# A change to a kernel

A Trainium2 kernel in raw Bass. Each change is traced through the code before it is run; then its result is given, and at the end why.

## The inputs

From the reference program:

~~~python
D_MODEL = 1024
BATCH = 1
SEQ = 1024
DEPTH = 1
CTX_LEN = 256
GRID_W = 64
N_MIXERS = 4
GROUP_WIDTH = D_MODEL // N_MIXERS
HEAD_DIM = 64
N_HEADS = GROUP_WIDTH // HEAD_DIM
CHUNK = 64
CONV_K = 3
GLA_GATE_RANK = 16
GLA_GATE_NORM = 16.0
RWKV_DECAY_RANK = 32
RWKV_A_RANK = 32
RWKV_G_RANK = 64
RWKV_GN_EPS = 64e-5
SSM_STATE = 128
SSM_GROUPS = 2
SSM_HPG = N_HEADS // SSM_GROUPS
SSM_XBC = GROUP_WIDTH + 2 * SSM_GROUPS * SSM_STATE
N_EXPERTS = 64
TOP_K = 8
EXPERT_DIM = 256
SHARED_DIM = 256
ROUTED_SCALE = 2.5
MOE_BLOCK = 128
RMS_EPS = 1e-6
IN_SPLITS = (
    GROUP_WIDTH, GROUP_WIDTH, GROUP_WIDTH, GROUP_WIDTH, GLA_GATE_RANK, GLA_GATE_RANK,
    GROUP_WIDTH, GROUP_WIDTH, GROUP_WIDTH, RWKV_DECAY_RANK, RWKV_DECAY_RANK, RWKV_A_RANK, RWKV_G_RANK,
    GROUP_WIDTH, SSM_XBC, N_HEADS, N_HEADS,
    3 * GROUP_WIDTH, GROUP_WIDTH, N_HEADS, N_HEADS, N_HEADS, N_HEADS,
)
IN_WIDTH = sum(IN_SPLITS)
kernel_name = "hymba_style_bidir_hybrid_moe_block"
~~~

The reference program's inputs, by name, type and shape:

~~~text
x: float32 [1, 1024, 1024]
c: float32 [1, 1024]
ctx: float32 [1, 256, 1024]
c_ctx: float32 [1024]
norm1_g: float32 [1, 1024]
norm2_g: float32 [1, 1024]
w_mod: float32 [1, 1024, 6144]
b_mod: float32 [1, 6144]
w_in: float32 [1, 1024, 4056]
w_out: float32 [1, 1024, 1024]
gla_gate_w2: float32 [1, 2, 16, 256]
gla_gate_b: float32 [1, 2, 256]
gla_norm_g: float32 [1, 256]
rwkv_w_w2: float32 [1, 2, 32, 256]
rwkv_w0: float32 [1, 2, 256]
rwkv_a_w2: float32 [1, 32, 256]
rwkv_a0: float32 [1, 256]
rwkv_g_w2: float32 [1, 64, 256]
rwkv_k_k: float32 [1, 256]
rwkv_k_a: float32 [1, 256]
rwkv_r_k: float32 [1, 4, 64]
rwkv_ln_g: float32 [1, 256]
rwkv_ln_b: float32 [1, 256]
ssm_conv_w: float32 [1, 3, 3, 768]
ssm_conv_b: float32 [1, 768]
ssm_A_log: float32 [1, 2, 4]
ssm_dt_bias: float32 [1, 2, 4]
ssm_D: float32 [1, 4]
ssm_norm_g: float32 [1, 256]
dn_conv_w: float32 [1, 3, 3, 768]
dn_A_log: float32 [1, 2, 4]
dn_dt_bias: float32 [1, 2, 4]
dn_norm_g: float32 [1, 256]
router_w: float32 [1, 1024, 64]
router_bias: float32 [1, 64]
exp_w_gate: float32 [1, 64, 1024, 256]
exp_w_up: float32 [1, 64, 1024, 256]
exp_w_down: float32 [1, 64, 256, 1024]
sh_w_gate: float32 [1, 1024, 256]
sh_w_up: float32 [1, 1024, 256]
sh_w_down: float32 [1, 256, 1024]
final_norm_g: float32 [1024]
~~~

## The kernel

This version passes the check below. Parts that the changes do not touch are left out, as marked.

~~~python
import concourse.bass as bass
from concourse import mybir
from contextlib import ExitStack
F32 = mybir.dt.float32
I32 = mybir.dt.int32
U32 = mybir.dt.uint32
ALU = mybir.AluOpType
ACT = mybir.ActivationFunctionType
AX = mybir.AxisListType
P = 128
D = 1024
KC = D // P
SEQ, CTX = 1024, 256
XT, CT = SEQ // P, CTX // P
NT = XT + CT
TOK = NT * P
GW = 256
NH, HD = 4, 64
# ... lines 19 to 31 left out
B_R, B_WL, B_GL = 1056, 1824, 1920
# ... lines 33 to 36 left out
        self.arena, self.at = arena, at
    def take(self, *shape):
        n = 1
        for s in shape:
            n *= s
        view = self.arena[:, self.at:self.at + n]
        self.at += n
        assert self.at <= self.arena.shape[1], ("SBUF is full", self.at)
        if len(shape) == 2:
            view = view.rearrange("p (a b) -> p a b", a=shape[0])
        elif len(shape) == 3:
            view = view.rearrange("p (a b c) -> p a b c", a=shape[0], b=shape[1])
        elif len(shape) == 4:
            view = view.rearrange("p (a b c d) -> p a b c d", a=shape[0], b=shape[1], c=shape[2])
        return view
# ... lines 52 to 57 left out
        self.eng, self.sem, self.n, self.shift = eng, sem, 0, 0
# ... lines 59 to 78 left out
    for _ in range(3):
# ... lines 80 to 122 left out
    TT = nc.gpsimd.tensor_tensor
# ... lines 124 to 141 left out
    sem = lambda n: ctx.semaphore(n)
    made, ident_made, zeroed, picks = (sem("constants_made"), sem("identity_made"), sem("vectors_zeroed"),
                                       sem("row_picks_made"))
    c_in, vec_in, gates_b, act_in = (sem("conditions_loaded"), sem("mod_vectors_loaded"), sem("mod_gate_bias_loaded"),
                                     sem("silu_ready"))
# ... lines 147 to 149 left out
    sq, xn_ready, turned, out = (sem("squares_summed"), sem("xn_ready"), sem("x_turned"),
                                 [sem("h_written_by_act"), sem("h_written_by_dve")])
    rows_done, rows_out, cols_done, cols_out, gate_done, gate_out, vch = (
        sem("mod_rows_done"), sem("mod_rows_out"), sem("mod_columns_turned"), sem("mod_columns_out"),
        sem("gates_spread"), sem("gates_out"), sem("front_chain"))
    W = cr.take(3, KC, D)
# ... lines 156 to 161 left out
    ss, rs, ri, rt = (cr.take(NT) for _ in range(4))
    junk = k.hT[:, 0, 0:D]
    ps = k.ps
# ... lines 165 to 172 left out
        def _(pool):
            nc.gpsimd.memset(sc, 0.0).then_inc(zeroed, 1)
            nc.gpsimd.memset(SEL, 0.0).then_inc(zeroed, 1)
            constants(nc, k, pool, made, ident_made)
            pool.wait_ge(zeroed, 2)
            for n in range(2):
                nc.gpsimd.memset(SEL[64 * n:64 * n + 1, 0], 1.0).then_inc(picks, 1)
                nc.gpsimd.memset(SEL[64 * n + 32:64 * n + 33, 1], 1.0).then_inc(picks, 1)
# ... lines 181 to 306 left out
    sem = lambda n: ctx.semaphore(name + n)
    w_ready = [sem("_w_even_loaded"), sem("_w_odd_loaded")]
    first = [sem(f"_w_first_{c}_loaded") for c in range(KC // 2)]
    used, done = sem("_w_used"), sem("_product_done")
    out = [sem("_even_product_out"), sem("_odd_product_out")]
    W = cr.take(2, KC, 512)
    view = w_in[0].rearrange("(p c) n -> p c n", c=KC)
# ... lines 314 to 326 left out
        def _(sp):
            for g, (at, width, dest, by_token) in enumerate(groups):
                if g >= 2:
                    sp.wait_ge(used, g - 1)
                if g == 0:
                    for c in range(KC // 2):
                        cs = slice(2 * c, 2 * c + 2)
                        sp.dma_start(W[:, 0, cs, 0:width], view[:, cs, at:at + width]).then_inc(first[c], 16)
                else:
                    sp.dma_start(W[:, g % 2, :, 0:width], view[:, :, at:at + width]).then_inc(w_ready[g % 2], 16)
# ... lines 337 to 364 left out
        def _(act):
            leave(act, nc.scalar.copy, 0)
        @block.vector
        def _(dve):
            leave(dve, nc.vector.tensor_copy, 1)
def project_conv(nc, k, ctx, cr, w_in, name, groups, U, C, conv_w, conv_b, T):
    sem = lambda n: ctx.semaphore(name + n)
    w_ready = [sem("_w_even_loaded"), sem("_w_odd_loaded")]
    first = [sem(f"_w_first_{c}_loaded") for c in range(KC // 2)]
    used, done = sem("_w_used"), sem("_product_done")
    out = sem("_product_out")
    w_raw, w_turned, w_out, acc, silu, tr, vch = (sem("_conv_w_loaded"), sem("_conv_w_turned"), sem("_conv_w_ready"),
                                                  sem("_conv_sum_done"), sem("_conv_silu_done"),
                                                  sem("_token_tile_ready"), sem("_conv_chain"))
    tile_out = [sem("_token_tile_out_by_act"), sem("_token_tile_out_by_dve")]
    W = cr.take(2, KC, 512)
# ... lines 381 to 385 left out
    view = w_in[0].rearrange("(p c) n -> p c n", c=KC)
# ... lines 387 to 501 left out
    sem = lambda n: ctx.semaphore("gla_" + n)
# ... lines 503 to 506 left out
    O = W0.rearrange("p (d t) (s n) -> p d (t s) n", d=2, s=2)
# ... lines 508 to 511 left out
    S, SM, tmp, tmp2 = cr.take(2, 2, 2 * HD), cr.take(2, 2, HD), cr.take(2, 2, HD), cr.take(2, 2, HD)
    glT, W2 = cr.take(TOK), cr.take(2 * GW)
    CH, DS = cr.take(4 * NT), cr.take(2 * GW)
    WG, W = cr.take(KC, 32), (W0, cr.take(KC, 2 * GW))
    view = w_in[0].rearrange("(p c) n -> p c n", c=KC)
    LOW = 3
    ROW = 32 * LOW
    wg_in, qk_in, vg_in, w2_in = (sem("low_w_loaded"), [sem(f"qk_w_{c}_loaded") for c in range(KC // 2)],
                                  sem("vg_w_loaded"), sem("gate_w_loaded"))
# ... lines 521 to 523 left out
    low_done, low_out = sem("low_rank_done"), sem("low_rank_out")
    done, out = sem("product_done"), [sem("even_product_out"), sem("odd_product_out")]
    z_ready, expd, ln, ls = sem("gate_ready"), sem("gate_exp_chain"), sem("log1p_ready"), sem("log_sigmoid_ready")
    sums, sums_out, sums_turned, dec_out = (sem("chunk_sums"), sem("chunk_sums_out"), sem("chunk_sums_turned"),
                                            sem("decays"))
    cum, exps, scaled, qk_turned, turned_out = (sem("cumulated"), sem("exps"), sem("scaled"), sem("qk_turned"),
                                                sem("qk_turned_out"))
    score, update, masked, state, result, result_out, vch = (sem("scores"), sem("updates"), sem("masked"), sem("state"),
                                                             sem("result"), sem("result_out"), sem("dve_chain"))
# ... lines 533 to 544 left out
        at = GW if (g == 0 and t < CT) else 0
# ... lines 546 to 548 left out
        def _(sp):
            sp.dma_start(WG, view[:, :, A_GL:A_GL + 32]).then_inc(wg_in, 16)
            for c in range(KC // 2):
                cs = slice(2 * c, 2 * c + 2)
                sp.dma_start(W[0][:, cs], view[:, cs, A_Q:A_Q + 2 * GW]).then_inc(qk_in[c], 16)
            sp.wait_ge(w2_zero, 1)
            for j in range(LOW):
                for d in range(2):
                    sp.dma_start(W2[32 * j + 16 * d:32 * j + 16 * d + 16, d * GW:(d + 1) * GW],
                                 gate_w2[0, d]).then_inc(w2_in, 16)
            sp.dma_start(W2[ROW:ROW + 1, :], gate_b.rearrange("a d n -> a (d n)")).then_inc(w2_in, 16)
            sp.dma_start(W[1], view[:, :, A_Q + 2 * GW:A_Q + 4 * GW]).then_inc(vg_in, 16)
        @block.gpsimd
        def _(pool):
            nc.gpsimd.memset(CH, 0.0).then_inc(ch_zero, 1)
            pool.wait_ge(ch_zero, 1)
            nc.gpsimd.tensor_copy(CH[:, 2 * NT - 2:2 * NT], k.blk[64][:, 0:P:64]).then_inc(ch_made, 1)
            nc.gpsimd.memset(QT, 0.0).then_inc(qt_zero, 1)
            nc.gpsimd.memset(S[:, 0], 0.0).then_inc(s_zero, 1)
# ... lines 568 to 812 left out
def head_norm_gate(nc, k, ctx, cr, name, O, G, norm_g, y_dram, m):
    sem = lambda n: ctx.semaphore(name + "_post_" + n)
    gain_in, silu, ready, written, vch = sem("gain_loaded"), sem("silu"), sem("ready"), sem("written"), sem("chain")
    gain = cr.take(GW)
    SQ = cr.take(XT, GW)
    GS = cr.take(XT, GW)
    Y = cr.take(XT, GW)
    ss, rs, rt = (cr.take(XT * NH) for _ in range(3))
# ... lines 821 to 823 left out
        def _(sp):
            sp.dma_start(gain, norm_g[0:1, :].to_broadcast([P, GW])).then_inc(gain_in, 16)
            sp.wait_ge(ready, 1)
            write_out(sp, Y, y_dram, m, written)
        @block.scalar
        def _(act):
            nc.scalar.activation(GS, G, ACT.Silu).then_inc(silu, 1)
        @block.vector
        def _(dve):
            chain = Chain(dve, vch)
            chain(nc.vector.tensor_tensor(Y, O[:, 0], O[:, 1], ALU.add))
            chain(nc.vector.tensor_tensor(SQ, Y, Y, ALU.mult))
            chain(nc.vector.tensor_reduce(ss, hv(SQ), AX.X, ALU.add))
            chain(nc.vector.tensor_scalar(ss, ss, 1.0 / HD, RMS_EPS, ALU.mult, ALU.add))
            rsqrt(nc, chain, ss, rs, rt)
            chain(nc.vector.tensor_tensor(hv(Y), hv(Y), over(rs, HD), ALU.mult))
            dve.wait_ge(gain_in, 16)
            chain(nc.vector.tensor_tensor(Y, Y, each(gain, XT), ALU.mult))
            dve.wait_ge(silu, 1)
            nc.vector.tensor_tensor(Y, Y, GS, ALU.mult).then_inc(ready, 1)
def decay_rates(nc, k, ctx, cr, name, raw, dt_bias, a_log, DT, A, beta_raw, BETA):
    sem = lambda n: ctx.semaphore(name + "_rate_" + n)
    par_in, v_ready, ea, ex, w_ready, ln, vch = (sem("loaded"), sem("abs_ready"), sem("exp_a_ready"),
                                                 sem("exp_ready"), sem("one_plus_ready"), sem("ln_ready"), sem("chain"))
    n = NT * 2 * NH
    bias, al = cr.take(2 * NH), cr.take(2 * NH)
# ... lines 850 to 852 left out
        def _(sp):
            sp.dma_start(bias, dt_bias.rearrange("a d h -> a (d h)").to_broadcast([P, 2 * NH])).then_inc(par_in, 16)
            sp.dma_start(al, a_log.rearrange("a d h -> a (d h)").to_broadcast([P, 2 * NH])).then_inc(par_in, 16)
        @block.scalar
        def _(act):
            act.wait_ge(par_in, 32)
            nc.scalar.activation(al, al, ACT.Exp).then_inc(ea, 1)
            act.wait_ge(v_ready, 1)
            if BETA is not None:
                nc.scalar.activation(BETA, beta_raw, ACT.Exp, scale=-1.0)
            nc.scalar.activation(u, u, ACT.Exp, scale=-1.0).then_inc(ex, 1)
            act.wait_ge(w_ready, 1)
            nc.scalar.activation(l, w, ACT.Ln).then_inc(ln, 1)
# ... lines 866 to 885 left out
def mamba(nc, k, ctx, cr, w_in, conv_w, conv_b, a_log, dt_bias, d_skip, norm_g, y_dram):
    sem = lambda n: ctx.semaphore("ssm_" + n)
# ... lines 888 to 890 left out
    RAW, DT, A = (cr.take(NT, 2 * NH) for _ in range(3))
# ... lines 892 to 896 left out
    cr = Carve(cr.arena, top)
    decay_rates(nc, k, ctx, Carve(cr.arena, cr.at), "ssm", RAW, dt_bias, a_log, DT, A, None, None)
    O = cr.take(2, XT, GW)
    top = cr.at
    SM, EX = cr.take(2, 2, 3 * NH), cr.take(2, 2, 3 * NH)
    LT, MT, XD, XE = cr.take(2, NH, P), cr.take(2, NH, P), cr.take(2, 2, GW), cr.take(2, 2, GW)
    S, tmp, tmp2 = cr.take(2, GW), cr.take(2, GW), cr.take(2, GW)
    sums_done, sums_out, caps, xe_ready, exps, mixed, outs, closed, s_zero, x_act, vch = (
        sem("sums_done"), sem("sums_out"), sem("caps"), sem("xe_ready"), sem("exps"), sem("mixed"), sem("outs_done"),
        sem("closed"), sem("state_zeroed"), sem("x_scaled"), sem("dve_chain"))
# ... lines 907 to 1037 left out
    cr = Carve(cr.arena, top)
    par_in, silu, ready, written, vch2 = (sem("post_loaded"), sem("post_silu"), sem("post_ready"), sem("post_written"),
                                          sem("post_chain"))
    gain, dsk = cr.take(GW), cr.take(NH)
    Y, SQ, GS = (cr.take(XT, GW) for _ in range(3))
    ss, rs, rt = (cr.take(XT * 2) for _ in range(3))
    with nc.Block() as block:
        @block.sync
        def _(sp):
            sp.dma_start(gain, norm_g[0:1, :].to_broadcast([P, GW])).then_inc(par_in, 16)
            sp.dma_start(dsk, d_skip[0:1, :].to_broadcast([P, NH])).then_inc(par_in, 16)
            sp.wait_ge(ready, 1)
            write_out(sp, Y, y_dram, 1, written)
        @block.scalar
        def _(act):
            nc.scalar.activation(GS, Z[:, CT:, :], ACT.Silu).then_inc(silu, 1)
# ... lines 1054 to 1092 left out
        at, prod = self.at, self.products
# ... lines 1094 to 1122 left out
        bank = lambda d, n: heads(self.b(d, n)[:, :])
        for after, what in ((0, ((self.D, 0),)), (1, ((self.D, 0),)), (2, ((self.D, 0),)),
                            (4, ((self.X, 0), (self.T1, 1))), (6, ((self.T1, 1),)), (8, ((self.T1, 1),))):
# ... lines 1126 to 1131 left out
        bank = lambda d, n: heads(self.b(d, n)[:, :])
        for after, what in ((0, ("DT",)), (1, ("DT", "Y")), (2, ("Y",)), (3, ("Y",)), (5, ("Y", "X")),
                            (7, ("Y", "X")), (9, ("Y",))):
# ... lines 1135 to 1150 left out
def half(n):
    return slice(HD * n, HD * n + HD)
# ... lines 1153 to 1157 left out
        self.b16, self.l32, self.l64, self.ident = (cr.take(HD) for _ in range(4))
# ... lines 1159 to 1169 left out
class Solve:
# ... lines 1171 to 1244 left out
        copy = self.nc.scalar.copy
# ... lines 1246 to 1257 left out
    def vector(self, dve, k, p):
# ... lines 1259 to 1262 left out
        TT, Y = self.nc.vector.tensor_tensor, self.Y[:, p % 2]
# ... lines 1264 to 1280 left out
NCH = 2 * NT
def deltanet(nc, k, ctx, cr, w_in, conv_w, a_log, dt_bias, norm_g, yT_dram):
    sem = lambda n: ctx.semaphore("dn_" + n)
    hv = heads
    H = Halves(nc, k, cr)
# ... lines 1286 to 1291 left out
    cr = Carve(cr.arena, top)
# ... lines 1293 to 1296 left out
    SQ = cr.take(4, TOK)
    RAW, V, SG, SU, SW, SL = (cr.take(NCH, 4, 2) for _ in range(6))
    GC, SS = cr.take(NCH, 2, 2), cr.take(2, NCH, 2)
    par, bias, al = cr.take(2, 2 * NH), cr.take(2, 2), cr.take(2, 2)
    par_in, ach, vch, sq, small, grams = (sem("rates_loaded"), sem("rates_act_chain"), sem("rates_chain"),
                                          sem("squares"), sem("gates_turned"), sem("norms_summed"))
    raw, u_rdy, e_rdy, w_rdy, l_rdy, gc_rdy, cum, cols, tr = (
# ... lines 1304 to 1308 left out
    with nc.Block() as block:
        @block.sync
        def _(sp):
            sp.dma_start(par[:, 0], dt_bias.rearrange("a d h -> a (d h)").to_broadcast([P, 2 * NH])).then_inc(par_in, 16)
            sp.dma_start(par[:, 1], a_log.rearrange("a d h -> a (d h)").to_broadcast([P, 2 * NH])).then_inc(par_in, 16)
# ... lines 1314 to 1378 left out
        def _(dve):
            chain = Chain(dve, vch)
            TT, TS, STT = nc.vector.tensor_tensor, nc.vector.tensor_scalar, nc.vector.scalar_tensor_tensor
# ... lines 1382 to 1426 left out
    O = cr.take(2 * XT, 2, HD)
# ... lines 1428 to 1433 left out
    S, t1, t2, RHS, UU, TQ = (cr.take(4, HD) for _ in range(6))
# ... lines 1435 to 1440 left out
    ks, rhs, us, uu, outs, moved, o_done, sch, t2_rdy, e3_used = (
# ... lines 1442 to 1451 left out
    with nc.Block() as block:
# ... lines 1453 to 1601 left out
        def _(dve):
            chain = Chain(dve, sch)
            gchain = Chain(dve, e3_used)
            TT, STT = nc.vector.tensor_tensor, nc.vector.scalar_tensor_tensor
# ... lines 1606 to 1623 left out
            def scaled(dst, src, cols, s):
# ... lines 1625 to 1683 left out
def turned_out(nc, k, ctx, cr, name, O, GZ, norm_g, yT_dram):
    sem = lambda n: ctx.semaphore(name + "_post_" + n)
    gain_in, ready, tr, yr, written, vch = (sem("gain_loaded"), sem("normed"), sem("turned"), sem("y_ready"),
                                            sem("written"), sem("chain"))
    gain = cr.take(2)
    SQ, ON = cr.take(2 * XT, 2, HD), cr.take(2 * XT, 2, HD)
    ss, rs, rt = (cr.take(2 * XT * 2) for _ in range(3))
    YT = cr.take(2, SEQ)
    fl = lambda b: b.rearrange("p c q j -> p (c q) j")
    with nc.Block() as block:
        @block.sync
        def _(sp):
            for q in range(2):
                sp.dma_start(gain[:, q:q + 1], norm_g[0:1, q * P:(q + 1) * P].rearrange("a p -> p a")).then_inc(
                    gain_in, 16)
            for n in range(4):
                q, h = n // 2, n % 2
                sp.wait_ge(yr, n + 1)
                sp.dma_start(yT_dram[q * P:(q + 1) * P, h * 512:(h + 1) * 512], YT[:, q, h * 512:(h + 1) * 512]).then_inc(
                    written, 16)
            sp.wait_ge(written, 64)
        @block.tensor
        def _(pe):
            pe.wait_ge(ready, 1)
            for n in range(4):
                q, h = n // 2, n % 2
                for c in range(8):
                    for a in range(2):
                        r = half(a)
                        last = nc.tensor.matmul(k.ps[n][r, c * HD:(c + 1) * HD], ON[r, h * 8 + c, q], k.ident[r, r],
                                                start=True, stop=True)
                last.then_inc(tr, 1)
        @block.vector
        def _(dve):
            chain = Chain(dve, vch)
            TT = nc.vector.tensor_tensor
            chain(TT(SQ, O, O, ALU.mult))
            chain(nc.vector.tensor_reduce(ss, fl(SQ), AX.X, ALU.add))
            chain(nc.vector.tensor_scalar(ss, ss, 1.0 / HD, RMS_EPS, ALU.mult, ALU.add))
            rsqrt(nc, chain, ss, rs, rt)
            TT(fl(ON), fl(O), over(rs, HD), ALU.mult).then_inc(ready, 1)
            dve.wait_ge(gain_in, 32)
            for n in range(4):
                q, h = n // 2, n % 2
                c = slice(h * 512, (h + 1) * 512)
                dve.wait_ge(tr, n + 1)
                nc.vector.scalar_tensor_tensor(YT[:, q, c], k.ps[n][:, :], gain[:, q:q + 1], GZ[:, q, c], ALU.mult,
                                               ALU.mult).then_inc(yr, 1)
def rwkv(nc, k, ctx, cr, low, w_in, w_w2, w0, a_w2, a0, g_w2, k_k, k_a, r_k, ln_g, ln_b, yT_dram):
    sem = lambda n: ctx.semaphore("rwkv_" + n)
# ... lines 1734 to 1843 stand in the diff
                    r = half(a)
                    nc.vector.tensor_copy(H.strict[r, d], k.strict[d][r, r])
# ... lines 1846 to 1867 stand in the diff
            chain(last)
# ... lines 1869 to 1898 stand in the diff
    PAIRS, FIRST = NT, CT
    expd, ready, n_ps, n_rdy, n_off, azk, q_ps, abr = (
        sem("exps"), sem("operands_ready"), sem("grams"), sem("n_ready"), sem("n_levels"), sem("azk_ready"),
        sem("query_grams"), sem("ab_ready"))
    t_ps, tb, rs, rhs, us, uu, outs, moved, o_done, och = (
        sem("turned"), sem("turned_out"), sem("right_sides"), sem("right_sides_out"), sem("u_ready"), sem("u_copied"),
        sem("out_ready"), sem("state_moved"), sem("o_written"), sem("scan_chain"))
    low_of = lambda p, d: min(chunk(2 * p, d), chunk(2 * p + 1, d))
    toks = lambda p, d: slice(low_of(p, d) * HD, (low_of(p, d) + 2) * HD)
# ... lines 1908 to 1914 left out
    with nc.Block() as block:
        @block.tensor
        def _(pe):
            def gram(bank, lhsT, rhs):
# ... lines 1919 to 1924 left out
            def gram_k(p):
# ... lines 1926 to 1929 left out
                gram(b_b, KS, ZS[:, p % 3]).then_inc(n_ps, 1)
            def gram_q(p):
# ... lines 1932 to 1935 left out
                gram(b_b, KS, RS[:, p % 3]).then_inc(q_ps, 1)
# ... lines 1937 to 2020 left out
        def _(pool):
            def gram_k(p):
                if p >= 2:
                    pool.wait_ge(inv.pe_s, (p - 2) * inv.NPE + 8)
                pool.wait_ge(n_rdy, p + 1)
                TT = nc.gpsimd.tensor_tensor
                TT(inv.N0[:, p % 2], NF, each(H.b16, 8), ALU.mult)
                TT(inv.N32[:, p % 2], NF, each(H.l32, 8), ALU.mult)
                TT(inv.N64[:, p % 2], NF, each(H.l64, 8), ALU.mult).then_inc(n_off, 1)
            weave_wide(PAIRS, None, None, gram_k, None, None, None, None, None)
        @block.scalar
        def _(act):
            def prepare(p):
                if p >= 1:
                    act.wait_ge(ready, p)
                for d in range(2):
                    t = toks(p, d)
                    src = lambda b: b[:, 2 * d:2 * d + 2, t]
# ... lines 2039 to 2056 left out
        def _(dve):
# ... lines 2058 to 2075 left out
            def gram_k(p):
# ... lines 2077 to 2079 left out
                masked(NF, b_a, H.strict).then_inc(n_rdy, 1)
                masked(AZK[:, p % 3], b_b, strictT).then_inc(azk, 1)
            def gram_q(p):
# ... lines 2083 to 2086 left out
                masked(AKR[:, p % 3], b_b, H.causal).then_inc(abr, 1)
            def result(p, u):
# ... lines 2089 to 2091 left out
                chain(TT(t1, S, four(b_s), ALU.add))
                for d in range(2):
                    last = TT(S[:, 2 * d:2 * d + 2], t1[:, 2 * d:2 * d + 2], over(DEC[:, chunk(s, d), d], HD), ALU.mult)
                last.then_inc(moved, 1)
                if p >= FIRST:
                    second = 2 * s >= NCH + 2 * CT
                    for d in range(2):
                        o, got = O[:, chunk(s, d) - 2 * CT], four(b_out)[:, 2 * d:2 * d + 2]
                        last = TT(o, o, got, ALU.add) if second else nc.vector.tensor_copy(o, got)
                    last.then_inc(o_done, 1)
                else:
                    dve.sem_inc(o_done, 1)
                dve.wait_ge(moved, s + 2)
                dve.wait_ge(o_done, s + 1)
            nc.vector.memset(S, 0.0).then_inc(moved, 1)
            dve.wait_ge(moved, 1)
            weave_wide(PAIRS, lambda stage, p: inv.vector(dve, stage, p), prepare, gram_k, gram_q, None, None, None, result)
    cr = Carve(cr.arena, free_later)
    SQ, ON = cr.take(2 * XT, 2, HD), cr.take(2 * XT, 2, HD)
    mu, ms, rs_, rt = (cr.take(2 * XT * 2) for _ in range(4))
# ... lines 2112 to 2119 stand in the diff
    fl = lambda b: b.rearrange("p c q j -> p (c q) j")
    quarter = lambda n: (n // 2, slice((n % 2) * 512, (n % 2) * 512 + 512))
# ... lines 2122 to 2128 stand in the diff
                sp.dma_start(yT_dram[q * P:(q + 1) * P, c], YT[:, q, c]).then_inc(written, 16)
# ... lines 2130 to 2136 stand in the diff
                nc.scalar.copy(GT[:, q, c], k.ps[n % 2][:, :]).then_inc(g_out, 1)
            for n in range(4):
                q, c = quarter(n)
                act.wait_ge(tr2, n + 1)
                nc.scalar.activation(YT[:, q, c], k.ps[4 + n % 2][:, :], ACT.Identity, bias=col[:, 4, q:q + 1],
                                     scale=col[:, 3, q:q + 1]).then_inc(scaled, 1)
# ... lines 2143 to 2154 stand in the diff
                q, c = quarter(n)
                if n >= 2:
                    pe.wait_ge(b_used, n - 1)
                nc.tensor.matmul(k.ps[2 + n % 2][:, :], k.blk[64], RK[:, q, c], start=True, stop=True).then_inc(bonus, 1)
            pe.wait_ge(normed, 1)
            for n in range(4):
                q, c = quarter(n)
                if n >= 2:
                    pe.wait_ge(scaled, n - 1)
                for m in range(8):
                    for a in range(2):
                        r = half(a)
                        last = nc.tensor.matmul(k.ps[4 + n % 2][r, m * HD:(m + 1) * HD], ON[r, (n % 2) * 8 + m, q],
                                                k.ident[r, r], start=True, stop=True)
                last.then_inc(tr2, 1)
        @block.vector
        def _(dve):
            chain = Chain(dve, pch)
            TT, TS, STT = nc.vector.tensor_tensor, nc.vector.tensor_scalar, nc.vector.scalar_tensor_tensor
            for q in range(2):
                last = STT(RK[:, q], R[:, q, CTX:], col[:, 2, q:q + 1], K[:, q, CTX:], ALU.mult, ALU.mult)
            last.then_inc(rk_rdy, 1)
# ... lines 2177 to 2183 left out
            TT(fl(ON), fl(O), over(rs_, HD), ALU.mult).then_inc(normed, 1)
            dve.wait_ge(rk_rdy, 1)
            for n in range(4):
                q, c = quarter(n)
                dve.wait_ge(bonus, n + 1)
                TT(RK[:, q, c], k.ps[2 + n % 2][:, :], V[:, q, CTX + c.start:CTX + c.stop], ALU.mult).then_inc(b_used, 1)
            dve.wait_ge(b_used, 4)
            for n in range(4):
                q, c = quarter(n)
                dve.wait_ge(scaled, n + 1)
# ... lines 2194 to 2196 left out
                TT(YT[:, q, c], YT[:, q, c], GT[:, q, c], ALU.mult).then_inc(yr, 1)
# ... lines 2198 to 2213 left out
def mixed_out(nc, k, ctx, cr, x, w_out, y_dram, yT_dram, xn_dram, X1, HT):
    sem = lambda n: ctx.semaphore("mix_" + n)
    w_in, y_in, x_in = [sem(f"w_{c}_loaded") for c in range(KC)], [sem("y_even"), sem("y_odd")], [sem("x_even"), sem("x_odd")]
    yt, mm, xt = sem("y_turned"), sem("product_done"), sem("xn_turned")
    ya, yd, x1, sq, xn, ha, hd, st, vch = (sem("yT_by_act"), sem("yT_by_dve"), sem("x1_ready"), sem("squares"),
# ... lines 2219 to 2225 left out
    Y, YT = cr.take(2, KY * P), cr.take(2, KY * P)
    X, XN, junk = (cr.take(2, D) for _ in range(3))
    ss, rs, ri = (cr.take(2, 1) for _ in range(3))
    rt = cr.take(1)
    ps = k.ps
    with nc.Block() as block:
# ... lines 2232 to 2290 left out
        def _(act):
            for t in range(XT + 1):
# ... lines 2293 to 2297 left out
                if t >= 1:
# ... lines 2299 to 2304 left out
                    for c in range(KC // 2):
                        last = nc.scalar.activation(HT[:, c, u * P:(u + 1) * P], ps[4][:, c * P:(c + 1) * P],
                                                    ACT.Identity, bias=k.add_col[1][0][:, c:c + 1],
                                                    scale=k.mul_col[1][0][:, c:c + 1])
# ... lines 2309 to 2340 left out
def shared_and_route(nc, k, ctx, cr, HT, router_w, router_b, wg, wu, wd, X1, base_dram, buf_dram, DST, WK, TAB, LAST,
                     IDX):
    sem = lambda n: ctx.semaphore("route_" + n)
    r_in, b_in, gu_in, d_in = sem("router_loaded"), sem("bias_loaded"), sem("gate_up_loaded"), sem("down_loaded")
    lg, sc, up, sil, hid, dn, vch = (sem("logits_ready"), sem("scores_ready"), sem("up_done"), sem("silu_done"),
                                     sem("hidden_ready"), sem("down_done"), sem("chain"))
    out, base, st = sem("product_gated"), sem("base_ready"), sem("base_stored")
    m_ready, cum, zero, tok, dst, bex_t, bex_r, zeroed, scat, idx_in, idx_f, idx_t = (
# ... lines 2349 to 2356 left out
    SG = cr.take(2, 512)
# ... lines 2358 to 2361 left out
    blk, nb_le, bx = cr.take(NTAB), cr.take(NTAB, NE), cr.take(2, NTAB)
# ... lines 2363 to 2368 left out
    with nc.Block() as block:
# ... lines 2370 to 2442 left out
        def _(act):
            act.wait_ge(lg, 1)
            nc.scalar.activation(SC, ps[0][:, :].rearrange("p (t e) -> p t e", e=NE), ACT.Sigmoid).then_inc(sc, 1)
            for n in range(4):
                act.wait_ge(up, n + 1)
                if n >= 2:
                    act.wait_ge(hid, n - 1)
                nc.scalar.activation(SG[:, n % 2], ps[1 + 2 * (n % 2)][:, :], ACT.Silu).then_inc(sil, 1)
        @block.vector
        def _(dve):
            chain = Chain(dve, vch)
            TT, TS, STT = nc.vector.tensor_tensor, nc.vector.tensor_scalar, nc.vector.scalar_tensor_tensor
# ... lines 2455 to 2543 left out
def experts(nc, k, ctx, cr, wg, wu, wd, xn_dram, y_dram, TAB, END, IDX):
# ... lines 2545 to 2556 left out
    WC, WDC = cr.take(2, 2, KC, ED), cr.take(2, D)
    SG, H, HT = cr.take(2, ED), cr.take(2, ED), cr.take(2, 2, P)
# ... lines 2559 to 2600 left out
        def _(pool):
            def gather(b):
                hold(pool, idx, b.n + 1)
                nc.gpsimd.indirect_dma_start(
                    out=G[:, b.q], out_offset=None, in_=xn_dram,
                    in_offset=bass.IndirectOffsetOnAxis(ap=ID[:, b.q], axis=0)).then_inc(g_in[b.q], 16)
            with pool.Fori(0, TRIPS + 1) as t:
                for off in range(2):
                    gather(Turn(t, off))
# ... lines 2610 to 2778 left out
def combine(nc, k, ctx, cr, base_dram, DST, WK, y_dram, final_g, out):
    sem = lambda n: ctx.semaphore("fin_" + n)
    NB = 2 * TOPK
    BY_DVE = 3
# ... lines 2783 to 2796 left out
        def _(pool):
            for n in range(XT * TOPK):
                t, s = n // TOPK, n % TOPK
                if t >= 2 and s < BY_DVE:
                    pool.wait_ge(used, (t - 2) * BY_DVE + s + 1)
                if t >= 2 and s == BY_DVE:
                    pool.wait_ge(summed, t - 1)
                nc.gpsimd.indirect_dma_start(
                    out=G[:, n % NB], out_offset=None, in_=y_dram,
                    in_offset=bass.IndirectOffsetOnAxis(ap=DST[:, t, s:s + 1], axis=0)).then_inc(g_in[n % NB], 16)
        @block.sync
        def _(sp):
            sp.dma_start(FG, final_g.rearrange("(a n) -> a n", a=1).to_broadcast([P, D])).then_inc(gain_in, 16)
            for t in range(XT):
                sp.dma_start(X1[:, t], base_dram[t * P:(t + 1) * P, :]).then_inc(base_in[t], 16)
            for t in range(XT):
                sp.wait_ge(ready, t + 1)
                sp.dma_start(out[0, t * P:(t + 1) * P, :], OUT[:, t % 2]).then_inc(st[t % 2], 16)
            for s in st:
                sp.wait_ge(s, 16 * (XT // 2))
# ... lines 2817 to 2884 left out
def block_kernel(nc, io, out):
    ctx = ExitStack()
    with ctx:
# ... lines 2888 to 2892 left out
        yT_dram = nc.dram_tensor("mixed_turned", (2 * GW, SEQ), F32, kind="Internal").ap()
# ... lines 2894 to 2922 left out
        DST, WK = small.take(XT, TOPK).bitcast(I32), small.take(XT, TOPK)
# ... lines 2924 to 2960 left out
~~~

## The check

Each version is built for the chip and then run in the instruction-level simulator with its race detector on. The run must end, and the outputs must be finite and agree with the reference within bounds. A version can fail by a data race, a semaphore race, a deadlock, NaN or inf, wrong values, a read of memory that it has not written, or a refusal by the build. The simulator fills memory that was never written with NaN and refuses most reads of bytes that still belong to an earlier tile.

## Change 1, to the kernel above

~~~diff
--- before.py
+++ after.py
@@ -1734,110 +1734,191 @@
     DECAY = -(2.718281828459045 ** -0.5)
     RKV = cr.take(6, TOK)
     free_later = cr.at
-    SIG, CUM = cr.take(4, TOK), cr.take(4, TOK)
-    gT = cr.take(TOK)
+    SIG = cr.take(4, TOK)
+    CUM = cr.take(4, TOK)
+    W = [Carve(cr.arena, cr.at - 4 * TOK).take(KC, 384)]
+    WGT = cr.take(TOK)
     DEC = cr.take(NCH, 2, 2)
     col = cr.take(6, 2)
+    bias = cr.take(7)
     MT = cr.take(2, HD)
+    H = Halves(nc, k, cr)
+    KZ, KB, TV = cr.take(2, TOK), cr.take(2, TOK), cr.take(NCH, 2, HD)
     top = cr.at
-    wT, aT = cr.take(TOK), cr.take(TOK)
-    project(nc, k, ctx, Carve(cr.arena, cr.at), w_in, "rwkv", [
-        (B_R, 384, RKV[:, 0:3], False), (B_R + 384, 384, RKV[:, 3:6], False),
-        (B_WL, 64, wT, False), (B_WL + 64, 32, aT, False), (B_GL, 64, gT, False)])
+    aT = cr.take(TOK)
+    W.append(cr.take(KC, 384))
+    M01 = cr.take(TOK)
+    WL = M01.rearrange("p (c n) -> p c n", c=KC)
+    W2, A2 = cr.take(2 * GW), cr.take(GW)
+    SQ = cr.take(2, TOK)
     R, K, V = RKV[:, 0:2], RKV[:, 2:4], RKV[:, 4:6]
     lo = Carve(cr.arena, low)
-    H = Halves(nc, k, lo)
-    KZ, KB, TV, O = lo.take(2, TOK), lo.take(2, TOK), lo.take(NCH, 2, HD), lo.take(2 * XT, 2, HD)
-    W2, A2, G2 = cr.take(2 * GW), cr.take(GW), cr.take(GW)
-    SQ, RN, AT, M01 = cr.take(2, TOK), cr.take(2, TOK), cr.take(2, TOK), cr.take(TOK)
-    w_zero, w_in_s, v_in, act_in, mm, sig, sq, ss, ln, vch = (
-        sem("w2_zeroed"), sem("w2_loaded"), sem("vectors_loaded"), sem("lowrank_ready"), sem("logits_ready"),
-        sem("sigmoids_out"), sem("squares"), sem("square_sums"), sem("norm_logs"), sem("prep_chain"))
-    kap, tr, cums, decs = sem("keys_scaled"), sem("v_turned"), sem("cumulated"), sem("decays_ready")
-    eps, vsum = sem("norms_ready"), sem("sums_with_eps")
-    out = [sem("v_out_by_act"), sem("v_out_by_dve")]
+    O = lo.take(2 * XT, 2, HD)
+    view = w_in[0].rearrange("(p c) n -> p c n", c=KC)
+    wl_in, kv_in, vr_in, w_zero, w2_in, a2_in, v_in, b_in = (
+        sem("low_w_loaded"), [sem(f"kv_w_{c}_loaded") for c in range(KC // 2)], sem("vr_w_loaded"),
+        sem("w2_zeroed"), sem("w2_loaded"), sem("a2_loaded"), sem("vectors_loaded"), sem("biases_loaded"))
+    low_done, a_out, tanh, gate_in = sem("low_rank_done"), sem("a_low_out"), sem("w_low_out"), sem("g_low_out")
+    done, out, mm, sig, sq, ss, ln, vch, sch = (
+        sem("product_done"), sem("product_out"), sem("logits_ready"), sem("sigmoids_out"), sem("squares"),
+        sem("square_sums"), sem("norm_logs"), sem("prep_chain"), sem("scan_ready"))
+    kap, tr, tv_out, cums, decs = (sem("keys_scaled"), sem("v_turned"), sem("v_out"), sem("cumulated"),
+                                   sem("decays_ready"))
     blocks = [(0, 512), (512, 512), (1024, 256)]
+    late = [(CTX, 512), (CTX + 512, 512)]
     jobs = [(g, b) for g in range(6) for b in range(3)]
+    mains = [(m, to, span) for m, to in enumerate((2, 3, 4, 5, 0, 1)) for span in (blocks if to >= 2 else late)]
+    bank = lambda p: k.ps[(p + 3) % 4]
+    K_DONE, V_DONE, GATED = 6, 12, 9
+    SQUARES, NORMS, ROOTS, TURNS = 7, 9, 10, 12
     with nc.Block() as block:
         @block.sync
         def _(sp):
-            sp.wait_ge(w_zero, 3)
+            for at, w, to in ((B_WL, 64, 0), (B_GL, 64, 64), (B_WL + 64, 32, 128)):
+                sp.dma_start(WL[:, :, to:to + w], view[:, :, at:at + w]).then_inc(wl_in, 16)
+            for c in range(KC // 2):
+                cs = slice(2 * c, 2 * c + 2)
+                sp.dma_start(W[0][:, cs], view[:, cs, B_R + GW:B_R + GW + 384]).then_inc(kv_in[c], 16)
+            sp.wait_ge(w_zero, 1)
             for d in range(2):
-                sp.dma_start(W2[32 * d:32 * d + 32, d * GW:(d + 1) * GW], w_w2[0, d]).then_inc(w_in_s, 16)
-            sp.dma_start(W2[64:65, :], w0.rearrange("a d n -> a (d n)")).then_inc(w_in_s, 16)
-            sp.dma_start(A2[0:32, :], a_w2[0]).then_inc(w_in_s, 16)
-            sp.dma_start(A2[32:33, :], a0).then_inc(w_in_s, 16)
-            sp.dma_start(G2[0:64, :], g_w2[0]).then_inc(w_in_s, 16)
+                sp.dma_start(W2[32 * d:32 * d + 32, d * GW:(d + 1) * GW], w_w2[0, d]).then_inc(w2_in, 16)
+            for j in range(4):
+                sp.dma_start(A2[32 * j:32 * j + 32, :], a_w2[0]).then_inc(a2_in, 16)
+            for g in range(6):
+                src = w0[0:1, g // 2] if g < 4 else a0
+                sp.dma_start(bias[:, g:g + 1], src[0:1, (g % 2) * P:(g % 2 + 1) * P].rearrange("a p -> p a")).then_inc(
+                    b_in, 16)
+            sp.dma_start(W[1][:, :, 0:P], view[:, :, B_R + 640:B_R + 768]).then_inc(vr_in, 16)
+            sp.dma_start(W[1][:, :, P:384], view[:, :, B_R:B_R + GW]).then_inc(vr_in, 16)
             for n, v in enumerate((k_k, k_a, r_k.rearrange("a h d -> a (h d)"), ln_g, ln_b)):
                 for q in range(2):
                     sp.dma_start(col[:, n, q:q + 1], v[0:1, q * P:(q + 1) * P].rearrange("a p -> p a")).then_inc(v_in, 16)
+        @block.tensor
+        def _(pe):
+            pe.wait_ge(wl_in, 48)
+            for n, (a, w) in enumerate(blocks):
+                for c in range(KC):
+                    nc.tensor.matmul(k.ps[4 + n][:, 0:w], WL[:, c, 0:P], k.hT[:, c, a:a + w], start=(c == 0),
+                                     stop=(c == KC - 1))
+                for c in range(KC):
+                    j = slice(32 * (c % 4), 32 * (c % 4) + 32)
+                    last = nc.tensor.matmul(k.ps[n][j, 0:w], WL[:, c, P:160], k.hT[:, c, a:a + w], start=(c < 4),
+                                            stop=(c >= 4))
+                last.then_inc(low_done, 1)
+            def logits(n):
+                if n == 0:
+                    pe.wait_ge(w2_in, 32)
+                    pe.wait_ge(a2_in, 64)
+                    pe.wait_ge(tanh, 3)
+                    pe.wait_ge(gate_in, 3)
+                if n >= 4:
+                    pe.wait_ge(sig, n - 3)
+                (g, b), (a, w) = jobs[n], blocks[jobs[n][1]]
+                if g < 4:
+                    ins = nc.tensor.matmul(k.ps[4 + n % 4][:, 0:w], W2[0:64, g * P:(g + 1) * P], WGT[0:64, a:a + w],
+                                           start=True, stop=True)
+                else:
+                    ins = nc.tensor.matmul(k.ps[4 + n % 4][:, 0:w], A2[:, (g - 4) * P:(g - 3) * P], aT[:, a:a + w],
+                                           start=True, stop=True)
+                ins.then_inc(mm, 1)
+            def key_sums(n):
+                if n == 0:
+                    pe.wait_ge(sig, len(jobs))
+                    pe.wait_ge(sq, 1)
+                if n >= 4:
+                    pe.wait_ge(ln, n - 3)
+                a, w = blocks[n % 3]
+                nc.tensor.matmul(k.ps[4 + n % 4][:, 0:w], k.blk[64], SQ[:, n // 3, a:a + w], start=True,
+                                 stop=True).then_inc(ss, 1)
+            def turn_v(n):
+                if n == 0:
+                    pe.wait_ge(out, V_DONE)
+                    pe.wait_ge(ln, 4)
+                if n >= 2:
+                    pe.wait_ge(tv_out, n - 1)
+                for c in range(4):
+                    for q in range(2):
+                        for a in range(2):
+                            r = half(a)
+                            at = (c * 2 + q) * HD
+                            last = nc.tensor.matmul(k.ps[6 + n % 2][r, at:at + HD],
+                                                    V[r, q, (4 * n + c) * HD:(4 * n + c + 1) * HD], k.ident[r, r],
+                                                    start=True, stop=True)
+                last.then_inc(tr, 1)
+            for p, (m, to, (a, w)) in enumerate(mains):
+                if p == 1:
+                    pe.wait_ge(a_out, 3)
+                if m == 3:
+                    pe.wait_ge(vr_in, 32)
+                if p >= 4:
+                    pe.wait_ge(out, p - 3)
+                for c in range(KC):
+                    if p == 0 and c % 2 == 0:
+                        pe.wait_ge(kv_in[c // 2], 16)
+                    last = nc.tensor.matmul(bank(p)[:, 0:w], W[m // 3][:, c, (m % 3) * P:(m % 3 + 1) * P],
+                                            k.hT[:, c, a:a + w], start=(c == 0), stop=(c == KC - 1))
+                last.then_inc(done, 1)
+                for n in (2 * p, 2 * p + 1):
+                    if n < len(jobs):
+                        logits(n)
+                for n in (2 * (p - NORMS), 2 * (p - NORMS) + 1):
+                    if 0 <= n < 6:
+                        key_sums(n)
+                for n in (2 * (p - TURNS), 2 * (p - TURNS) + 1):
+                    if 0 <= n < 5:
+                        turn_v(n)
         @block.scalar
         def _(act):
-            nc.scalar.activation(wT[0:64, :], wT[0:64, :], ACT.Tanh).then_inc(act_in, 1)
-            act.wait_ge(kap, 1)
-            for q in range(2):
-                last = nc.scalar.activation(SQ[:, q], RN[:, q], ACT.Square)
-            last.then_inc(sq, 1)
-            for n, (g, b) in enumerate(jobs):
-                act.wait_ge(mm, n + 1)
-                a, w = blocks[b]
-                dst = SIG[:, g, a:a + w] if g < 4 else AT[:, g - 4, a:a + w]
-                nc.scalar.activation(dst, k.ps[n % 4][:, 0:w], ACT.Sigmoid).then_inc(sig, 1)
-            act.wait_ge(eps, 1)
-            nc.scalar.activation(SQ, SQ, ACT.Ln).then_inc(ln, 1)
-            act.wait_ge(ln, 1)
-            nc.scalar.activation(SQ, SQ, ACT.Exp, scale=-0.5).then_inc(ln, 1)
-            for n in range(0, 5, 2):
-                act.wait_ge(tr, n + 1)
-                nc.scalar.copy(TV[:, 4 * n:4 * n + 4], k.ps[4 + n % 2][:, :].rearrange(
-                    "p (c q j) -> p c q j", c=4, q=2)).then_inc(out[0], 1)
+            for n, (a, w) in enumerate(blocks):
+                act.wait_ge(low_done, n + 1)
+                nc.scalar.activation(WGT[0:64, a:a + w], k.ps[4 + n][0:64, 0:w], ACT.Tanh).then_inc(tanh, 1)
+            for n, (a, w) in enumerate(blocks):
+                nc.scalar.activation(WGT[64:P, a:a + w], k.ps[4 + n][64:P, 0:w], ACT.Sigmoid).then_inc(gate_in, 1)
+            act.wait_ge(b_in, 96)
+            for p, (m, to, (a, w)) in enumerate(mains):
+                act.wait_ge(done, p + 1)
+                nc.scalar.copy(RKV[:, to, a:a + w], bank(p)[:, 0:w]).then_inc(out, 1)
+                for n in (2 * p, 2 * p + 1):
+                    if n < len(jobs):
+                        (g, b), (ja, jw) = jobs[n], blocks[jobs[n][1]]
+                        act.wait_ge(mm, n + 1)
+                        dst = SIG[:, g, ja:ja + jw] if g < 4 else KB[:, g - 4, ja:ja + jw]
+                        nc.scalar.activation(dst, k.ps[4 + n % 4][:, 0:jw], ACT.Sigmoid,
+                                             bias=bias[:, g:g + 1]).then_inc(sig, 1)
+                if p == SQUARES:
+                    act.wait_ge(kap, 1)
+                    for q in range(2):
+                        last = nc.scalar.activation(SQ[:, q], KZ[:, q], ACT.Square)
+                    last.then_inc(sq, 1)
+                for n in (2 * (p - ROOTS), 2 * (p - ROOTS) + 1):
+                    if 0 <= n < 6:
+                        ja, jw = blocks[n % 3]
+                        act.wait_ge(ss, n + 1)
+                        if n == 0:
+                            act.wait_ge(ss, 2)
+                        nc.scalar.activation(SQ[:, n // 3, ja:ja + jw], k.ps[4 + n % 4][:, 0:jw], ACT.Ln,
+                                             bias=bias[:, 6:7]).then_inc(ln, 1)
+                if p == ROOTS + 2:
+                    act.wait_ge(ln, 6)
+                    nc.scalar.activation(SQ, SQ, ACT.Exp, scale=-0.5).then_inc(ln, 1)
+                for n in (2 * (p - TURNS - 1), 2 * (p - TURNS - 1) + 1):
+                    if 0 <= n < 4:
+                        act.wait_ge(tr, n + 1)
+                        nc.scalar.copy(TV[:, 4 * n:4 * n + 4], k.ps[6 + n % 2][:, :].rearrange(
+                            "p (c q j) -> p c q j", c=4, q=2)).then_inc(tv_out, 1)
+            act.wait_ge(tr, 5)
+            nc.scalar.copy(TV[:, 16:20], k.ps[6][:, :].rearrange("p (c q j) -> p c q j", c=4, q=2)).then_inc(tv_out, 1)
             act.wait_ge(cums, 1)
             for d in range(2):
                 ends = CUM[:, 2 * d:2 * d + 2].rearrange("p q (c j) -> p c q j", j=HD)[:, :, :, (HD - 1) * (1 - d)]
                 last = nc.scalar.activation(DEC[:, :, d], ends, ACT.Exp, scale=DECAY)
             last.then_inc(decs, 1)
-        @block.tensor
-        def _(pe):
-            pe.wait_ge(w_in_s, 96)
-            pe.wait_ge(act_in, 1)
-            for n, (g, b) in enumerate(jobs):
-                if n >= 4:
-                    pe.wait_ge(sig, n - 3)
-                a, w = blocks[b]
-                if g < 4:
-                    ins = nc.tensor.matmul(k.ps[n % 4][:, 0:w], W2[0:65, g * P:(g + 1) * P], wT[0:65, a:a + w],
-                                           start=True, stop=True)
-                else:
-                    ins = nc.tensor.matmul(k.ps[n % 4][:, 0:w], A2[0:33, (g - 4) * P:(g - 3) * P], aT[0:33, a:a + w],
-                                           start=True, stop=True)
-                ins.then_inc(mm, 1)
-            pe.wait_ge(sq, 1)
-            for q in range(2):
-                for b, (a, w) in enumerate(blocks):
-                    n = q * 3 + b
-                    if n >= 2:
-                        pe.wait_ge(vsum, n - 1)
-                    nc.tensor.matmul(k.ps[6 + n % 2][:, 0:w], k.blk[64], SQ[:, q, a:a + w], start=True,
-                                     stop=True).then_inc(ss, 1)
-            for n in range(5):
-                if n >= 2:
-                    pe.wait_ge(out[n % 2], (n - 2) // 2 + 1)
-                for c in range(4):
-                    for q in range(2):
-                        for a in range(2):
-                            r = half(a)
-                            at = (c * 2 + q) * HD
-                            last = nc.tensor.matmul(k.ps[4 + n % 2][r, at:at + HD],
-                                                    V[r, q, (4 * n + c) * HD:(4 * n + c + 1) * HD], k.ident[r, r],
-                                                    start=True, stop=True)
-                last.then_inc(tr, 1)
         @block.vector
         def _(dve):
             chain = Chain(dve, vch)
             TT, TS, STT = nc.vector.tensor_tensor, nc.vector.tensor_scalar, nc.vector.scalar_tensor_tensor
             nc.vector.memset(W2[0:64, :], 0.0).then_inc(w_zero, 1)
-            nc.vector.memset(wT[64:65, :], 1.0).then_inc(w_zero, 1)
-            nc.vector.memset(aT[32:33, :], 1.0).then_inc(w_zero, 1)
+            nc.vector.memset(bias[:, 6:7], 1e-6).then_inc(b_in, 16)
             H.build(nc, k, chain)
             for d in range(2):
                 for a in range(2):
@@ -1846,22 +1927,18 @@
                     nc.vector.tensor_copy(MT[r, d], k.strictT[d][r, r])
                     last = nc.vector.tensor_copy(H.causal[r, d], k.incl[d][r, r])
             chain(last)
-            nc.vector.memset(M01, 1.0)
+            for n, (a, w) in enumerate(blocks):
+                dve.wait_ge(low_done, n + 1)
+                nc.vector.tensor_copy(aT[:, a:a + w], k.ps[n][:, 0:w]).then_inc(a_out, 1)
+            chain(nc.vector.memset(M01, 1.0))
+            chain(nc.vector.memset(M01[:, ::HD], 0.0))
             dve.wait_ge(v_in, 160)
-            TS(col[:, 5], col[:, 1], -1.0, 1.0, ALU.mult, ALU.add)
+            chain(TS(col[:, 5], col[:, 1], -1.0, 1.0, ALU.mult, ALU.add))
+            dve.wait_ge(out, K_DONE)
             for q in range(2):
-                last = TS(RN[:, q], K[:, q], col[:, 0, q:q + 1], None, ALU.mult)
+                last = TS(KZ[:, q], K[:, q], col[:, 0, q:q + 1], None, ALU.mult)
             last.then_inc(kap, 1)
             dve.wait_ge(kap, 1)
-            chain(nc.vector.memset(M01[:, ::HD], 0.0))
-            for q in range(2):
-                for b, (a, w) in enumerate(blocks):
-                    n = q * 3 + b
-                    dve.wait_ge(ss, n + 1)
-                    last = TS(SQ[:, q, a:a + w], k.ps[6 + n % 2][:, 0:w], 1e-6, None, ALU.add)
-                    last.then_inc(vsum, 1)
-            dve.wait_ge(vsum, 6)
-            dve.sem_inc(eps, 1)
             dve.wait_ge(sig, len(jobs))
             for g in range(4):
                 last = nc.vector.tensor_tensor_scan(CUM[:, g], M01, SIG[:, g], 0.0, ALU.mult, ALU.add)
@@ -1869,30 +1946,27 @@
             ends = CUM[:, 2:4].rearrange("p q (c j) -> p (q c) j", j=HD)[:, :, HD - 1:HD].to_broadcast(
                 [P, 2 * NCH, HD])
             chunks = lambda b: b.rearrange("p q (c j) -> p (q c) j", j=HD)
-            REV = RN
             TT(SIG[:, 0:2], CUM[:, 0:2], SIG[:, 0:2], ALU.subtract)
-            dve.wait_ge(ln, 2)
-            chain(STT(KZ, RN, -1.0, SQ, ALU.mult, ALU.mult))
+            dve.wait_ge(ln, 7)
+            chain(STT(KZ, KZ, -1.0, SQ, ALU.mult, ALU.mult))
+            for q in range(2):
+                last = TS(SQ[:, q], KB[:, q], col[:, 1, q:q + 1], col[:, 5, q:q + 1], ALU.mult, ALU.add)
+            chain(last)
+            STT(KB, KZ, -1.0, KB, ALU.mult, ALU.mult)
+            chain(TT(K, K, SQ, ALU.mult))
+            REV = SQ
             chain(TT(chunks(REV), ends, chunks(CUM[:, 2:4]), ALU.subtract))
             chain(TT(CUM[:, 2:4], REV, SIG[:, 2:4], ALU.add))
             nc.vector.tensor_copy(SIG[:, 2:4], REV).then_inc(cums, 1)
-            STT(KB, KZ, -1.0, AT, ALU.mult, ALU.mult)
-            for q in range(2):
-                last = TS(SQ[:, q], AT[:, q], col[:, 1, q:q + 1], col[:, 5, q:q + 1], ALU.mult, ALU.add)
-            chain(last)
-            chain(TT(K, K, SQ, ALU.mult))
-            for n in range(1, 5, 2):
-                dve.wait_ge(tr, n + 1)
-                nc.vector.tensor_copy(TV[:, 4 * n:4 * n + 4], k.ps[4 + n % 2][:, :].rearrange(
-                    "p (c q j) -> p c q j", c=4, q=2)).then_inc(out[1], 1)
             dve.wait_ge(cums, 1)
     INC, EXC = CUM, SIG
     cr = Carve(cr.arena, top)
     inv = Solve(nc, sem, cr, H, k.ps[0:3])
-    ZS, RS, AZK, ABR, AKR = (cr.take(3, 8, HD) for _ in range(5))
+    ZS, RS, AZK, ABR, AKR = (lo.take(3, 8, HD) for _ in range(5))
     BS, KS = cr.take(8, HD), cr.take(8, HD)
     TB, TK = cr.take(2, 8, HD), cr.take(2, 8, HD)
-    S, t1, RHS, UU = (cr.take(4, HD) for _ in range(4))
+    S, t1 = (lo.take(4, HD) for _ in range(2))
+    RHS, UU = (cr.take(4, HD) for _ in range(2))
     E = Carve(cr.arena, 12 * P).take(3, 8, HD)
     NF = Carve(cr.arena, 4 * P).take(8, HD)
     b_a, b_b, b_u, b_out, b_s = k.ps[3], k.ps[4], k.ps[5], k.ps[6], k.ps[7]
@@ -2112,8 +2186,8 @@
     RK, YT = cr.take(2, SEQ), cr.take(2, SEQ)
     cr = Carve(cr.arena, top)
     GT, G2 = cr.take(2, SEQ), cr.take(GW)
-    g2_in, gsig, normed, rk_rdy, gate, bonus, tr2, scaled, yr, written, pch = (
-        sem("post_g2_loaded"), sem("post_gate_sigmoid"), sem("post_normed"), sem("post_rk_ready"), sem("post_gate"),
+    g2_in, normed, rk_rdy, gate, bonus, tr2, scaled, yr, written, pch = (
+        sem("post_g2_loaded"), sem("post_normed"), sem("post_rk_ready"), sem("post_gate"),
         sem("post_bonus"), sem("post_turned"), sem("post_scaled"), sem("post_y_ready"), sem("post_written"),
         sem("post_chain"))
     g_out, b_used = sem("post_gate_out"), sem("post_bonus_added")
@@ -2122,7 +2196,7 @@
     with nc.Block() as block:
         @block.sync
         def _(sp):
-            sp.dma_start(G2[0:64, :], g_w2[0]).then_inc(g2_in, 16)
+            sp.dma_start(G2[64:P, :], g_w2[0]).then_inc(g2_in, 16)
             for n in range(4):
                 q, c = quarter(n)
                 sp.wait_ge(yr, n + 1)
@@ -2130,7 +2204,6 @@
             sp.wait_ge(written, 64)
         @block.scalar
         def _(act):
-            nc.scalar.activation(gT[0:64, :], gT[0:64, :], ACT.Sigmoid).then_inc(gsig, 1)
             for n in range(4):
                 q, c = quarter(n)
                 act.wait_ge(gate, n + 1)
@@ -2143,12 +2216,11 @@
         @block.tensor
         def _(pe):
             pe.wait_ge(g2_in, 16)
-            pe.wait_ge(gsig, 1)
             for n in range(4):
                 q, c = quarter(n)
                 if n >= 2:
                     pe.wait_ge(g_out, n - 1)
-                nc.tensor.matmul(k.ps[n % 2][:, :], G2[0:64, q * P:(q + 1) * P], gT[0:64, CTX + c.start:CTX + c.stop],
+                nc.tensor.matmul(k.ps[n % 2][:, :], G2[64:P, q * P:(q + 1) * P], WGT[64:P, CTX + c.start:CTX + c.stop],
                                  start=True, stop=True).then_inc(gate, 1)
             pe.wait_ge(rk_rdy, 1)
             for n in range(4):
~~~

### Trace

1. The diff in order.
 - Carving: `SIG`, `CUM`, `W[0]` laid over `CUM`, `WGT`, `bias` of 7 columns, `H`, `KZ`, `KB`, `TV`, then above `top` `aT`, `W[1]`, `M01` (aliased by `WL`), `W2`, `A2`, `SQ`. `O` stays in `lo`.
 - New semaphores `wl_in`, `kv_in`, `vr_in`, `w2_in`, `a2_in`, `v_in`, `b_in`, `a_out`, `tanh`, `gate_in`, `done`, `out`, `tv_out`.
 - `project` is removed and its products are fused into the PE block, over banks 0 to 7.
 - sp: new loads. PE: low rank, 16 main products, 18 logits, 6 key sums, 5 turns.
 - ACT: tanh, sigmoids, product copies, Ln, Exp, `TV` copies.
 - DVE: `bias[:, 6:7]` memset on `b_in`, `aT` copies, `M01`, `KZ` in place, `REV` moved to `SQ`.
 - Scan: five triple buffers, `S` and `t1` move to `lo`.
 - Post: the gate comes from `WGT[64:P]`, and `gsig` is removed.

2. Low-rank product. `WL` is 1280/8 = 160 columns per c. The loads fill 0:64, 64:128 and 128:160, and `wl_in` waits for all 48. Banks 4 to 6 take 128 rows. Banks 0 to 2 take quadrant `32*(c%4)` with `start=(c<4)`. Does one start erase another quadrant's partial sum? The Trainium skill's PSUM page makes the cleared region bank × written quadrants, so c=0..3 each clear their own and c=4..7 add. The result is four partial sums, and `A2` is replicated over four row blocks, so the K=128 product adds them. Closed.

3. Main products. m=0..3 have three spans each (p=0..11), and m=4,5 have two (p=12..15). m=0,1,2 read columns `B_R+256`.. as K0, K1, V0; m=3 reads `B_R+640` as V1; m=4,5 read `B_R`.. as R. This matches `(2,3,4,5,0,1)`. Banks: p=0 uses bank 3, p=1 bank 0. `if p == 1: pe.wait_ge(a_out, 3)` frees banks 0..2. p=4 waits `out` 1, p=15 waits 12. K is complete at `out` 6, V at 12. Closed.

4. Logits on banks 4..7. n=0 waits `tanh` 3 and `gate_in` 3, so the low-rank banks are free. n=4 waits `sig` 1, and n=17 (p=8) waits `sig` 14. On ACT, p=8 waits `done` 9, and PE issues that product before logits 16 and 17. There is no cycle.

5. Key sums. p=9 gives n=0,1 with `sig` 18 and `sq` 1. ACT reaches `SQUARES` at p=7 and waits `kap`, which needs only `out` 6 and `v_in` 160. n=4 (p=11) waits `ln` 1, made by ACT at p=10 after `ss` 2. n=5 waits `ln` 2. At p=12 ACT has Ln 4 and 5, waits `ln` 6, and Exp makes 7. DVE waits 7 before touching `KZ` and `SQ`. Closed.

6. Turns on banks 6 and 7. n=0 (p=12) waits `out` 12 and `ln` 4, which covers key sums 2 and 3 on those banks. n=2 (p=13) waits `tv_out` 1. ACT makes it at p=13 after `done` 14, already issued. n=4 (p=14) waits 3, made at ACT p=14. The tail waits `tr` 5 and copies bank 6. Closed.

7. Aliases. Does the `CUM` scan overwrite `W[0]` while PE reads it? The scan follows `dve.wait_ge(sig, len(jobs))`. Sigmoid 18 needs logits 17, issued after p=8, the last `W[0]` product, and matmuls complete in program order by the skill's TensorE page. `M01` is memset after `low_done` 3, the last `WL` read. Both close.

8. DVE tail. The `KZ` rewrite is chained, the `SQ` writes follow and are chained before `TT(K, K, SQ)`, and `REV = SQ` is written after that chain. `STT(KB, ...)` comes after the chained reads of `KB`. `cums` is raised after the chained `CUM` write. Closed.

9. Space. New `lo`: 2048 + 5·1536 + 2·256 = 10240 columns, which is `KC*TOK`. The old `lo`: `KZ` and `KB` 5120, `TV` 2560, `O` 2048, and `H` (four of 64, plus `strict` and `causal` if each is `(2, HD)`) 512, also 10240. Above `RKV`, the scan has `top` 19939 + 3584 = 23523 plus `Solve`, against 11740 + 11776 = 23516 before, a growth of 7 columns (`bias`). The prep phase is 28899. The start offset and the whole of `Solve` are left out, so the total cannot be formed.

10. Post phase. `SQ, ON, mu.., RK, YT` take 8320 columns from `free_later`, inside the 10240 of `SIG` and `CUM`, so `WGT` and `col` survive. `G2[64:P]` and `WGT[64:P]` share their partitions. `WGT[64:P]` was written under `gate_in`, in an earlier block. Closed.

11. Zeroing and weights. DVE zeroes `W2[0:64]`, sp waits `w_zero` 1, and the loads reach `w2_in` 32, which PE awaits. `a2_in` reaches 64. Both waits equal their totals.

12. `b_in`. The increments are six DMAs, `for g in range(6): ... .then_inc(b_in, 16)`, making 96, and `nc.vector.memset(bias[:, 6:7], 1e-6).then_inc(b_in, 16)`, making 112 in all. The only wait is `act.wait_ge(b_in, 96)`. Does another line hold ACT until the seventh arrives? Before it ACT waits only `low_done`, which depends on `wl_in` and PE. Nothing orders the memset after the DMAs; it stands near the head of the DVE block. So 96 can be reached by the memset and five DMAs, with the sixth column still in flight, or by six DMAs without the memset. Partial DMA counts mix further: the skill's DMA page says that only the full count means all the data landed and an intermediate value does not tell which bytes did.

13. Could the missing ordering be supplied later for the readers? `bias=bias[:, g:g + 1]` is read from p=0 on with g=0, and for g=5 from n=15 (p=7). `mm` comes from PE, which waits `w2_in` and `a2_in`, never `b_in`. Earlier loads on the same sp queue do not order the bias loads; the skill's DMA page says completion is not FIFO per issuing engine. For column 6, `kap` at p=7 follows the DVE memset through later chained work and so orders it; the DMA columns are each read before that wait. The wait is therefore ambiguous on every schedule, and a data race on a `bias` column follows from it.

14. Ranking. The slots, banks and other counts hold. The fault met first is the `b_in` wait at 96 of 112, with increments from two unordered producers that can each make up the count. The likely report is a semaphore race at that wait; the unordered read of a bias column comes after it as a data race.

Verdict before the run: it fails with a semaphore race (chance of passing: 6 in 100).

### Result

The version failed with a semaphore race.

~~~text
SemaphoreRace: Activation (I-10361) waits for semaphore $110 rwkv_biases_loaded >= 96, which can be met by DVE (I-10463) (incremented it to 16), SP (I-10001) (incremented it to 32), SP (I-10002) (incremented it to 48), SP (I-10003) (incremented it to 64), SP (I-10004) (incremented it to 80), SP (I-10005) (incremented it to 96) and also by SP (I-10001) (incremented it to 32), SP (I-10002) (incremented it to 48), SP (I-10003) (incremented it to 64), SP (I-10004) (incremented it to 80), SP (I-10005) (incremented it to 96), SP (I-10006) (incremented it to 112): on hardware the wait may pass after either.
~~~

## Trying a fix

Step 12 found this fault. In the message, DVE (I-10463) is the `bias[:, 6:7]` memset and SP (I-10001) to (I-10006) are the six bias loads; any 96 of their 112 pass the Activation wait. It must count all seven increments.

~~~diff
--- before.py
+++ after.py
@@ -1875,5 +1875,5 @@
             for n, (a, w) in enumerate(blocks):
                 nc.scalar.activation(WGT[64:P, a:a + w], k.ps[4 + n][64:P, 0:w], ACT.Sigmoid).then_inc(gate_in, 1)
-            act.wait_ge(b_in, 96)
+            act.wait_ge(b_in, 112)
             for p, (m, to, (a, w)) in enumerate(mains):
                 act.wait_ge(done, p + 1)
~~~

At 112 the wait needs all six loads and the memset, so every bias column is ordered before its readers. The count is reachable: the memset stands before any DVE wait, and the loads wait only for `w_zero`. The other multi-load waits in the block, 48, 32, 64, 32 and 160, equal their totals. What remains is a later fault that this early stop hid, in the fused banks, the reused columns or the scan. Chance of passing: 86 in 100.

The patched version passed the check.

The run confirms that 112 is reachable and clears the report, in the simulator; no chip ran it. The patch cures the fault. "It must count all seven increments" is too strong: a semaphore of its own for the memset would leave 96 exact. The patch makes the first product copy and the sigmoids wait for a memset that only the `Ln` activations need.

## Why change 1 failed

The rule comes from the message: two different sets of unordered increments may not both be able to make up the count of one wait. The DMA page adds that an intermediate count does not tell which bytes have landed.

Before the change the two kinds of producer were apart. Six loads raised `w_in_s` to the 96 that PE awaited, the memsets raised `w_zero`, and DVE added 1e-6 itself.

A chip would be exposed too: the wait can pass with a load in flight, and `bias=bias[:, g:g + 1]` could then read old bytes. Wrong sigmoids would follow; not run.

The trace in hindsight. The forecast was right, and step 12 decided it. Two side remarks are inexact. Step 1 lists `v_in` and `out` as new semaphores, but the version before the change already had both (`out` as a pair). Step 5 says `kap` needs only `out` 6 and `v_in` 160, while DVE also waits `low_done` 1 to 3 before it; the low-rank products precede every main product, so the closing stands. Neither touches the fault. Step 13's claim that `kap` orders the memset of column 6 was not needed; no run shows it. Its data race on a bias column is likely but was not reported by any run, and the patched version does not have it, since `b_in` 112 requires all six loads and the memset. The pass of the patched version supports, in the simulator, the closings of steps 2 to 8, 10 and 11, and shows that the SBUF total which step 9 left open fits, as the patch changes one count and no space.

To carry over. When an increment is added to a semaphore that other instructions already count up, add up every increment and compare the total with the wait. If the wait is below the total, each increment that it does not count and that could stand in for a counted one must be ordered after the wait or after the increments that it counts; otherwise the wait does not say which producers finished.
